# Spacing instructions ahead of the bias-spreading shuffles in the expert loop on the vector engine

A Trainium2 kernel in raw Bass, reviewed for correctness before it was run.

## The reference

~~~python
import jax, jax.numpy as jnp
from jax import lax
import numpy as np
D_MODEL = 1024
BATCH = 1
SEQ = 512
DEPTH = 1
CHUNK = 64
POOL_WIDTH = 512
POOL_WINDOWS = (2, 4, 8, 16)
POOL_GROUPS = len(POOL_WINDOWS)
POOL_GROUP_DIM = POOL_WIDTH // POOL_GROUPS
MLSTM_WIDTH = 1024
MLSTM_HEADS = 4
MLSTM_HEAD_DIM = MLSTM_WIDTH // MLSTM_HEADS
CONV_WIDTH = 4
N_BRANCHES = 2
SPLITS = (POOL_WIDTH,
          POOL_WIDTH + MLSTM_WIDTH,
          POOL_WIDTH + 2 * MLSTM_WIDTH,
          POOL_WIDTH + 3 * MLSTM_WIDTH,
          POOL_WIDTH + 3 * MLSTM_WIDTH + 2 * MLSTM_HEADS)
IN_COLS = SPLITS[-1] + N_BRANCHES * D_MODEL
N_EXPERTS = 32
TOP_K = 4
D_FF = D_MODEL
SWIGLU_ALPHA = 1.702
SWIGLU_LIMIT = 7.0
EXPERT_BLOCK = 128
LN_EPS = 1e-5
DEEPNORM_ALPHA = (2.0 * DEPTH) ** 0.25
DEEPNORM_BETA = (8.0 * DEPTH) ** -0.25
kernel_name = 'hybrid_pool_mlstm_moe_encoder'
def layer_norm(x, g, b):
    xf = x.astype(jnp.float32)
    mu = xf.mean(-1, keepdims=True)
    var = jnp.square(xf - mu).mean(-1, keepdims=True)
    return ((xf - mu) * lax.rsqrt(var + LN_EPS) * g + b).astype(x.dtype)
def pool_mixer(p, w_pool, b_pool, ls_pool):
    B, S, _ = p.shape
    pf = p.astype(jnp.float32)
    cs = jnp.pad(jnp.cumsum(pf, axis=1), ((0, 0), (1, 0), (0, 0)))
    t = jnp.arange(S)
    outs = []
    for gi, w in enumerate(POOL_WINDOWS):
        sl = slice(gi * POOL_GROUP_DIM, (gi + 1) * POOL_GROUP_DIM)
        csg = cs[:, :, sl]
        start = jnp.maximum(t + 1 - w, 0)
        win_sum = csg[:, 1:] - csg[:, start]
        cnt = jnp.minimum(t + 1, w).astype(jnp.float32)[None, :, None]
        outs.append(win_sum / cnt - pf[:, :, sl])
    pooled = jnp.stack(outs, axis=2).astype(p.dtype)
    mixed = jnp.einsum('bsgc,gcd->bsgd', pooled, w_pool).reshape(B, S, POOL_WIDTH) + b_pool
    return mixed * ls_pool
def causal_depthwise_conv(u, w, b):
    C = u.shape[-1]
    y = lax.conv_general_dilated(u, w[:, None, :].astype(u.dtype), window_strides=(1,),
                                 padding=[(CONV_WIDTH - 1, 0)],
                                 dimension_numbers=('NWC', 'WIO', 'NWC'),
                                 feature_group_count=C)
    return y + b
def mlstm_chunkwise(q, k, v, i_pre, f_pre):
    B, H, S, Dh = q.shape
    nc = S // CHUNK
    def to_chunks(a):
        return jnp.moveaxis(a.reshape(B, H, nc, CHUNK, *a.shape[3:]), 2, 0)
    log_f = jax.nn.log_sigmoid(f_pre)
    xs = (to_chunks(q), to_chunks(k), to_chunks(v), to_chunks(i_pre), to_chunks(log_f))
    causal = jnp.tril(jnp.ones((CHUNK, CHUNK), dtype=bool))
    def step(carry, inp):
        C, n, m = carry
        qc, kc, vc, ic, lfc = inp
        b = jnp.cumsum(lfc, axis=-1)
        d_log = jnp.where(causal, b[..., :, None] - b[..., None, :] + ic[..., None, :], -jnp.inf)
        m_inter = b + m[..., None]
        m_t = jnp.maximum(m_inter, d_log.max(-1))
        w_intra = jnp.exp(d_log - m_t[..., None])
        s = jnp.einsum('bhtd,bhsd->bhts', qc, kc) * w_intra
        w_inter = jnp.exp(m_inter - m_t)
        num = (jnp.einsum('bhts,bhse->bhte', s, vc)
               + w_inter[..., None] * jnp.einsum('bhed,bhtd->bhte', C, qc))
        den = s.sum(-1) + w_inter * jnp.einsum('bhd,bhtd->bht', n, qc)
        h = num / jnp.maximum(jnp.abs(den), jnp.exp(-m_t))[..., None]
        g = b[..., -1]
        w_log = g[..., None] - b + ic
        m_new = jnp.maximum(g + m, w_log.max(-1))
        decay = jnp.exp(g + m - m_new)
        w_state = jnp.exp(w_log - m_new[..., None])
        C_new = decay[..., None, None] * C + jnp.einsum('bhse,bhsd->bhed', vc * w_state[..., None], kc)
        n_new = decay[..., None] * n + jnp.einsum('bhs,bhsd->bhd', w_state, kc)
        return (C_new, n_new, m_new), h
    init = (jnp.zeros((B, H, Dh, Dh), jnp.float32),
            jnp.zeros((B, H, Dh), jnp.float32),
            jnp.zeros((B, H), jnp.float32))
    _, h = lax.scan(step, init, xs)
    return jnp.moveaxis(h, 0, 2).reshape(B, H, S, Dh)
def hybrid_mixer(xn, w_in, conv_w, conv_b, w_q, w_k, b_if, mh_gain, w_pool, b_pool, ls_pool,
                 w_branch_pool, w_branch_mlstm, w_out):
    B, S, _ = xn.shape
    H, Dh = MLSTM_HEADS, MLSTM_HEAD_DIM
    proj = xn @ w_in
    p, u, v, o_pre, if_pre, gates = jnp.split(proj, list(SPLITS), axis=-1)
    y_pool = pool_mixer(p, w_pool, b_pool, ls_pool) @ w_branch_pool
    uc = jax.nn.silu(causal_depthwise_conv(u, conv_w, conv_b)).reshape(B, S, H, Dh)
    q = jnp.einsum('bshd,hde->bhse', uc, w_q) * (Dh ** -0.5)
    k = jnp.einsum('bshd,hde->bhse', uc, w_k)
    vh = v.reshape(B, S, H, Dh).transpose(0, 2, 1, 3)
    gif = (if_pre + b_if).astype(jnp.float32)
    i_pre = gif[..., :H].transpose(0, 2, 1)
    f_pre = gif[..., H:].transpose(0, 2, 1)
    h = mlstm_chunkwise(q.astype(jnp.float32), k.astype(jnp.float32), vh.astype(jnp.float32), i_pre, f_pre)
    h = h.transpose(0, 2, 1, 3)
    mu = h.mean(-1, keepdims=True)
    var = jnp.square(h - mu).mean(-1, keepdims=True)
    hn = ((h - mu) * lax.rsqrt(var + LN_EPS)).reshape(B, S, MLSTM_WIDTH) * mh_gain
    h_out = (jax.nn.sigmoid(o_pre.astype(jnp.float32)) * hn).astype(xn.dtype)
    y_mlstm = h_out @ w_branch_mlstm
    g = jax.nn.sigmoid(gates.astype(jnp.float32)).reshape(B, S, N_BRANCHES, D_MODEL).astype(xn.dtype)
    merged = g[:, :, 0] * y_pool + g[:, :, 1] * y_mlstm
    return merged @ w_out
def clamped_swiglu(h):
    x_glu, x_lin = h[..., ::2], h[..., 1::2]
    x_glu = jnp.minimum(x_glu, SWIGLU_LIMIT)
    x_lin = jnp.clip(x_lin, -SWIGLU_LIMIT, SWIGLU_LIMIT)
    return x_glu * jax.nn.sigmoid(SWIGLU_ALPHA * x_glu) * (x_lin + 1.0)
def moe_ffn(x, w_router, b_router, w_e1, b_e1, w_e2, b_e2):
    B, S, D = x.shape
    T = B * S
    xt = x.reshape(T, D)
    logits = (xt @ w_router + b_router).astype(jnp.float32)
    top_val, top_idx = lax.top_k(logits, TOP_K)
    gate = jax.nn.softmax(top_val, axis=-1).astype(x.dtype)
    A = T * TOP_K
    e_flat = top_idx.reshape(A).astype(jnp.int32)
    tok_flat = jnp.arange(A, dtype=jnp.int32) // TOP_K
    g_flat = gate.reshape(A)
    order = jnp.argsort(e_flat, stable=True)
    e_sorted = e_flat[order]
    counts = jnp.zeros((N_EXPERTS,), jnp.int32).at[e_flat].add(1)
    padded = (counts + EXPERT_BLOCK - 1) // EXPERT_BLOCK * EXPERT_BLOCK
    start = jnp.cumsum(counts) - counts
    padded_end = jnp.cumsum(padded)
    padded_start = padded_end - padded
    rank = jnp.arange(A, dtype=jnp.int32) - start[e_sorted]
    dest = padded_start[e_sorted] + rank
    n_rows = -(-(A + N_EXPERTS * (EXPERT_BLOCK - 1)) // EXPERT_BLOCK) * EXPERT_BLOCK
    n_blocks = n_rows // EXPERT_BLOCK
    row_tok = jnp.zeros((n_rows,), jnp.int32).at[dest].set(tok_flat[order])
    row_gate = jnp.zeros((n_rows,), x.dtype).at[dest].set(g_flat[order])
    block_e = jnp.minimum(
        jnp.searchsorted(padded_end, jnp.arange(n_blocks, dtype=jnp.int32) * EXPERT_BLOCK, side='right'),
        N_EXPERTS - 1).astype(jnp.int32)
    x_rows = xt[row_tok].reshape(n_blocks, EXPERT_BLOCK, D)
    def expert_block(args):
        xb, e = args
        hb = xb @ w_e1[e] + b_e1[e]
        return clamped_swiglu(hb) @ w_e2[e] + b_e2[e]
    y_rows = lax.map(expert_block, (x_rows, block_e)).reshape(n_rows, D)
    y = jnp.zeros((T, D), x.dtype).at[row_tok].add(y_rows * row_gate[:, None])
    return y.reshape(B, S, D)
def setup_inputs(seed: int = 0) -> dict:
    key = jax.random.key(seed)
    ks = jax.random.split(key, 32)
    f32 = jnp.float32
    L, D, H = DEPTH, D_MODEL, MLSTM_HEADS
    def nrm(k, shape, scale):
        return jax.random.normal(k, shape, f32) * scale
    b_if = jnp.concatenate([
        nrm(ks[8], (L, H), 0.1),
        jnp.broadcast_to(jnp.linspace(3.0, 6.0, H, dtype=f32), (L, H)) + nrm(ks[9], (L, H), 0.1)], axis=-1)
    return {
        'x': nrm(ks[0], (BATCH, SEQ, D), 1.0),
        'ln0_g': 1.0 + nrm(ks[1], (D,), 0.02),
        'ln0_b': nrm(ks[2], (D,), 0.02),
        'w_in': nrm(ks[3], (L, D, IN_COLS), D ** -0.5),
        'conv_w': nrm(ks[4], (L, CONV_WIDTH, MLSTM_WIDTH), CONV_WIDTH ** -0.5),
        'conv_b': nrm(ks[5], (L, MLSTM_WIDTH), 0.02),
        'w_q': nrm(ks[6], (L, H, MLSTM_HEAD_DIM, MLSTM_HEAD_DIM), MLSTM_HEAD_DIM ** -0.5),
        'w_k': nrm(ks[7], (L, H, MLSTM_HEAD_DIM, MLSTM_HEAD_DIM), MLSTM_HEAD_DIM ** -0.5),
        'b_if': b_if,
        'mh_gain': 1.0 + nrm(ks[10], (L, MLSTM_WIDTH), 0.02),
        'w_pool': nrm(ks[11], (L, POOL_GROUPS, POOL_GROUP_DIM, POOL_GROUP_DIM), POOL_GROUP_DIM ** -0.5),
        'b_pool': nrm(ks[12], (L, POOL_WIDTH), 0.02),
        'ls_pool': 1.0 + nrm(ks[13], (L, POOL_WIDTH), 0.02),
        'w_branch_pool': nrm(ks[14], (L, POOL_WIDTH, D), POOL_WIDTH ** -0.5),
        'w_branch_mlstm': nrm(ks[15], (L, MLSTM_WIDTH, D), MLSTM_WIDTH ** -0.5),
        'w_out': nrm(ks[16], (L, D, D), D ** -0.5 * DEEPNORM_BETA),
        'ln1_g': 1.0 + nrm(ks[17], (L, D), 0.02),
        'ln1_b': nrm(ks[18], (L, D), 0.02),
        'w_router': nrm(ks[19], (L, D, N_EXPERTS), D ** -0.5),
        'b_router': nrm(ks[20], (L, N_EXPERTS), 0.01),
        'w_e1': nrm(ks[21], (L, N_EXPERTS, D, 2 * D_FF), D ** -0.5),
        'b_e1': nrm(ks[22], (L, N_EXPERTS, 2 * D_FF), 0.02),
        'w_e2': nrm(ks[23], (L, N_EXPERTS, D_FF, D), D_FF ** -0.5 * DEEPNORM_BETA),
        'b_e2': nrm(ks[24], (L, N_EXPERTS, D), 0.02),
        'ln2_g': 1.0 + nrm(ks[25], (L, D), 0.02),
        'ln2_b': nrm(ks[26], (L, D), 0.02),
    }
def reference(x, ln0_g, ln0_b, w_in, conv_w, conv_b, w_q, w_k, b_if, mh_gain, w_pool, b_pool, ls_pool,
              w_branch_pool, w_branch_mlstm, w_out, ln1_g, ln1_b, w_router, b_router, w_e1, b_e1,
              w_e2, b_e2, ln2_g, ln2_b):
    h = layer_norm(x, ln0_g, ln0_b)
    for l in range(DEPTH):
        mix = hybrid_mixer(h, w_in[l], conv_w[l], conv_b[l], w_q[l], w_k[l], b_if[l], mh_gain[l],
                           w_pool[l], b_pool[l], ls_pool[l], w_branch_pool[l], w_branch_mlstm[l], w_out[l])
        h = layer_norm(DEEPNORM_ALPHA * h + mix, ln1_g[l], ln1_b[l])
        ffn = moe_ffn(h, w_router[l], b_router[l], w_e1[l], b_e1[l], w_e2[l], b_e2[l])
        h = layer_norm(DEEPNORM_ALPHA * h + ffn, ln2_g[l], ln2_b[l])
    return h
_drawn_inputs = setup_inputs
def setup_inputs(seed=0):
    import zlib
    import numpy as np
    out = dict(_drawn_inputs(seed))
    spreads = {}
    factors = {'conv_b': 6.122,
     'mh_gain': 18.121,
     'b_pool': 4.089,
     'ls_pool': 16.832,
     'b_router': 3.82,
     'b_e1': 8.0,
     'b_e2': 6.422,
     'ln2_g': 22.238,
     'ln2_b': 22.134}
    for name, (base, spread) in spreads.items():
        noise = np.random.default_rng([zlib.crc32(name.encode()), seed]).standard_normal(out[name].shape)
        drawn = base * np.exp(spread * noise) if base else spread * noise
        out[name] = __import__('jax').numpy.asarray(drawn.astype(out[name].dtype))
    for name, factor in factors.items():
        out[name] = (out[name] * factor).astype(out[name].dtype)
    return out
~~~

## The kernel before

This version failed with a data race:

~~~text
RaceCondition: Single-core race (core 0)
WRITE(rest) without proper synchronization with prior op READ(rest) which is DVE instruction #751, but this WRITE is only synchronized with DVE instructions through #750.
Prior Instruction I-1953 : DVE TensorTensor wait:S[y_stored]>=R[DVE_tmp_1950] out=[dt.float32@rest_set+10240:[[12288, 128], [1, 1024]]] in=[dt.float32@ps_set+2048:[[4096, 128], [1, 1024]], dt.float32@rest_set+4352:[[12288, 128], [0, 4], [1, 256]]] op=AluOpType.add  update:S[y_ready]++1
Current Instruction I-1963 : DVE StreamShuffle wait:S[b2_landed]>=R[DVE_tmp_1960] out=[dt.float32@rest_set+4352:[[12288, 128], [1, 256]]] in=[dt.float32@rest_set+4096:[[12288, 128], [1, 256]]] mask=(0, 0, 0, 0, 0, 0, 0, 0, 0, 0, 0, 0, 0, 0, 0, 0, 0, 0, 0, 0, 0, 0, 0, 0, 0, 0, 0, 0, 0, 0, 0, 0)  update:S[b2_spread]++1
~~~

Parts that the change does not touch are left out, as marked.

~~~python
from contextlib import ExitStack
import concourse.bass as bass
from concourse import mybir
F32 = mybir.dt.float32
U32 = mybir.dt.uint32
I32 = mybir.dt.int32
ALU = mybir.AluOpType
ACT = mybir.ActivationFunctionType
X_AXIS = mybir.AxisListType.X
P = 128
BANK = 512
def build_program(nc, A, out):
    _, S, D = A["x"].shape
    NT = S // P
    KD = D // P
    _, TAPS, MW = A["conv_w"].shape
    _, H, DH, _ = A["w_q"].shape
    _, PG, PGD, _ = A["w_pool"].shape
    PW = PG * PGD
    _, _, E = A["w_router"].shape
    FF = A["w_e2"].shape[2]
    KF = FF // P
    MC = MW // P
    CHANNEL_ROWS = (TAPS + 2) * MC + 2 * PG
    EC = DH // P
    TOPK = 4
    LN_EPS = 1e-5
    DEEP_ALPHA = 2.0 ** 0.25
    GLU_ALPHA = 1.702
    GLU_LIMIT = 7.0
    COL_P, COL_U, COL_V, COL_O = 0, PW, PW + MW, PW + 2 * MW
    COL_IF = PW + 3 * MW
    COL_G = COL_IF + 2 * H
    PANEL = 2 * P
    RING = 4
    WINDOWS = [2 ** (g + 1) for g in range(PG)]
    PAD = WINDOWS[-1]
    CPAD = TAPS - 1
    UST = S + CPAD + 1
    PST = S + PAD
    VW = DH + 1
    W_COLS = NT * S - P * NT * (NT - 1) // 2
    CAP = P
    ROUNDS = S // CAP
    N_ITER = ROUNDS * E
    NO_TOKEN = 1 << 20
    CG = 4
    TB = P // CG
    NB = CAP // TB
    HW_ = 2 * FF // CG
    YW = D // CG
# ... lines 52 to 56 left out
    x1_dram = nc.dram_tensor("x1_rows", (S, D), F32, kind="Internal").ap()
    y_dram = nc.dram_tensor("expert_rows", (S, TOPK, D), F32, kind="Internal").ap()
    y_quarters = y_dram.rearrange("t k (g n) -> (t k g) n", g=CG)
    with ExitStack() as ctx:
        def sb(name, cols, dt=F32, parts=P):
            return ctx.enter_context(nc.sbuf_tensor(name, [parts, cols], dt))
        def sem(name):
            return ctx.enter_context(nc.semaphore(name))
# ... lines 65 to 68 left out
        XT_AT = D
        B1_AT = XT_AT + KD * CAP
        B2_AT = B1_AT + 2 * FF
        HID_AT = B2_AT + D
        HID_COLS = NB * HW_ // 2
        Y_AT = HID_AT + 5 * HID_COLS
        REST_COLS = max(Y_AT + NB * YW, RING * KD * PANEL + MC * S)
# ... lines 76 to 91 left out
        inv_cnt = sb("inv_cnt", PAD)
        stat = sb("stat", 96)
        wr = sb("w_router_sb", KD * E)
        br = sb("b_router_sb", E)
# ... lines 96 to 121 left out
        U_AT = KD * S
        V_AT = U_AT + MC * UST
        MIX_AT = V_AT + NT * H * VW
        P_AT = MIX_AT + PG * S
        Q_AT = P_AT + PG * PST
        K_AT = Q_AT + EC * S
        QK_AT = Q_AT + PG * S
        TMP_AT = QK_AT + 2 * H * EC * DH
        SIG_O_AT = TMP_AT + W_COLS
        assert SIG_O_AT + S <= W1_COLS + W2_COLS + P and P_AT + KD * D <= TMP_AT
        UC_AT = RING * KD * PANEL
        MERGE_ROWS = 2 * KD + PG + MC
# ... lines 134 to 156 left out
        m_row = m_line[0:H, :]
        tile_stats = cut(stat, 0, NT, 16)
        var_all, rstd_all, newton_all = (tile_stats[:, :, c:c + 1] for c in (13, 14, 15))
        SLOTS_AT = N_ITER + 2
        FLOAT_AT = SLOTS_AT + NB * N_ITER
        SPREAD_AT = FLOAT_AT + N_ITER
        IOTA_AT = SPREAD_AT + NB * P
# ... lines 164 to 172 left out
        F_AT = 32
# ... lines 174 to 195 left out
        ps = ctx.enter_context(nc.psum_tensor("ps", [P, 8, BANK], F32))
# ... lines 197 to 300 left out
        PANELS = ([("v", COL_V + PANEL * n, n) for n in range(H)]
# ... lines 302 to 304 left out
        V_ORDER = [NT * (h0 + h) + i for h0 in range(0, H, 2) for i in range(NT) for h in range(2)]
# ... lines 306 to 313 left out
        PANEL_LAST = ([("v", NT * n + NT - 1) for n in range(H)] + [("p", 2 * n + 1) for n in range(PW // PANEL)]
                      + [("u", 2 * n + 1) for n in range(MW // PANEL)] + [("o", 2 * n + 1) for n in range(MW // PANEL)])
        S_AT = [(2, 0), (3, 0), (4, 0), (4, 256)]
# ... lines 317 to 319 left out
        W_AT = [S * j - P * j * (j - 1) // 2 for j in range(NT)]
# ... lines 321 to 400 left out
        def _(pool):
# ... lines 402 to 427 left out
            for g in range(CG):
                step(nc.gpsimd.memset(quarter[TB * g:TB * (g + 1), :], float(g)))
            nc.gpsimd.memset(stat[:, 67:68], 0.0).then_inc(consts_made, 1)
            for g in range(PG):
                pool.wait_ge(gemm_out, at[("p", g)] + 1)
# ... lines 433 to 497 left out
        def _(act):
# ... lines 499 to 503 left out
            def rstd(n):
                s0 = 16 * (n % 4)
                act.wait_ge(var_ready, n + 1)
                step(act.activation(stat[:, s0 + 14:s0 + 15], stat[:, s0 + 13:s0 + 14], ACT.Ln))
                act.activation(stat[:, s0 + 14:s0 + 15], stat[:, s0 + 14:s0 + 15], ACT.Exp, scale=-0.5).then_inc(rstd_ready, 1)
            def take(what, dst, func=ACT.Copy, scale=1.0):
                n = at[what]
# ... lines 511 to 648 left out
        def _(dve):
# ... lines 650 to 655 left out
            def piece_statistics(n, a, src):
                s0 = 16 * (n % 4)
                step(nc.vector.bn_stats(stat[:, s0 + 6 * a:s0 + 6 * a + 6], src))
            def close_statistics(n, pieces):
                s0 = 16 * (n % 4)
                step(nc.vector.bn_aggr(stat[:, s0 + 12:s0 + 14], stat[:, s0:s0 + 6 * pieces]))
                nc.vector.tensor_scalar(stat[:, s0 + 13:s0 + 14], stat[:, s0 + 13:s0 + 14], LN_EPS, None, ALU.add).then_inc(var_ready, 1)
            def statistics(n, src, width):
                pieces = max(1, width // BANK)
# ... lines 665 to 668 left out
            def newton(n):
                s0 = 16 * (n % 4)
                var, y, q = stat[:, s0 + 13:s0 + 14], stat[:, s0 + 14:s0 + 15], stat[:, s0 + 15:s0 + 16]
                dve.wait_ge(rstd_ready, n + 1)
                step(nc.vector.scalar_tensor_tensor(out=q, in0=y, scalar=var, in1=y, op0=ALU.mult, op1=ALU.mult))
                step(nc.vector.tensor_scalar(q, q, -0.5, 1.5, ALU.mult, ALU.add))
                step(nc.vector.tensor_tensor(y, y, q, ALU.mult))
                return y
            def layer_norm_center(n, t):
                s0 = 16 * (n % 4)
                step(nc.vector.scalar_tensor_tensor(out=t, in0=t, scalar=stat[:, s0 + 12:s0 + 13], in1=gain[:], op0=ALU.subtract, op1=ALU.mult))
            def layer_norm_scale(n, t, done):
                y = newton(n)
                nc.vector.scalar_tensor_tensor(out=t, in0=t, scalar=y, in1=bias[:], op0=ALU.mult, op1=ALU.add).then_inc(done, 1)
            for i in range(NT):
                dve.wait_ge(x_landed[i], 16)
                t = X0v[:, i, :]
                statistics(NORM0 + i, t, D)
                if i == 0:
                    dve.wait_ge(ln_landed, 32)
                layer_norm_center(NORM0 + i, t)
                layer_norm_scale(NORM0 + i, t, h0_ready)
            dve.wait_ge(if_done, 2)
            dve.wait_ge(small_landed, 16 * 7)
            dve.wait_ge(log_ready, 1)
            step(nc.vector.tensor_scalar(t1_row, ps[F_AT:F_AT + H, 3, :], gate_b[F_AT:F_AT + H, 1:2], 0.0, ALU.add, ALU.min))
            step(nc.vector.tensor_tensor(t1_row, t1_row, t0_row, ALU.subtract))
            dve.wait_ge(consts_made, 2)
            step(nc.vector.tensor_tensor_scan(f_row, ones[F_AT:F_AT + H, 0:S], t1_row, 0.0, ALU.mult, ALU.add))
            step(nc.vector.scalar_tensor_tensor(out=a_row, in0=ps[0:H, 2, :], scalar=gate_b[0:H, 0:1], in1=f_row, op0=ALU.add, op1=ALU.subtract))
            step(nc.vector.tensor_tensor_scan(m_row, ones[0:H, 0:S], a_row, 0.0, ALU.mult, ALU.max))
            nc.vector.tensor_tensor(em_row, f_row, m_row, ALU.add).then_inc(tot_ready, 1)
            dve.wait_ge(chan_ready, 1)
            r_b, r_g, r_bp, r_ls = TAPS * MC, (TAPS + 1) * MC, (TAPS + 2) * MC, (TAPS + 2) * MC + PG
            for c in range(MC):
                dve.wait_ge(gemm_out, at[("u", c)] + 1)
                for j in range(TAPS):
                    src = uT[:, c, j:j + S]
                    tap = chan[:, MC * j + c:MC * j + c + 1]
                    if j == 0:
                        step(nc.vector.tensor_scalar(ucT[:, c, :], src, tap, chan[:, r_b + c:r_b + c + 1], ALU.mult, ALU.add))
                        continue
                    ins = nc.vector.scalar_tensor_tensor(out=ucT[:, c, :], in0=src, scalar=tap, in1=ucT[:, c, :], op0=ALU.mult, op1=ALU.add)
                    if j == TAPS - 1:
                        ins.then_inc(conv_ready, 1)
                    else:
                        step(ins)
            dve.wait_ge(rows_tr, 1)
            nc.vector.tensor_copy(cols[:], ps[:, 2, 0:NT * 2 * H]).then_inc(cols_ready, 1)
            for g in range(PG):
                dve.wait_ge(mix_done, g + 1)
                nc.vector.tensor_scalar(mixT[:, g, :], ps[:, 4 + g, :], chan[:, r_bp + g:r_bp + g + 1], chan[:, r_ls + g:r_ls + g + 1],
                                        ALU.add, ALU.mult).then_inc(mixT_ready, 1)
            dve.wait_ge(cols_ready, 1)
            def head_args(h):
                dve.wait_ge(mb_done, h + 1)
                for j in range(NT):
                    if h >= 1:
                        dve.wait_ge(p_ready, NT * (h - 1) + j + 1)
                    nc.vector.tensor_scalar(wtmp[:, W_AT[j]:W_AT[j] + S - P * j], ps[:, 5, P * j:S], colv[:, j, h:h + 1], 0.0,
                                            ALU.subtract, ALU.max).then_inc(arg_ready, 1)
            def head_p(h):
                if h >= 2:
                    dve.wait_ge(pv_done, NT * (h - 1))
                dve.wait_ge(sc_done, h + 1)
                for j in range(NT):
                    dve.wait_ge(w_ready, NT * h + j + 1)
                    w = wtmp[:, W_AT[j]:W_AT[j] + S - P * j]
                    step(nc.vector.tensor_tensor(w[:, 0:P], w[:, 0:P], tri[:], ALU.mult))
                    b, c0 = S_AT[j]
                    nc.vector.tensor_tensor(Pm[h % 2][:, j, P * j:S], ps[:, b, c0:c0 + S - P * j], w, ALU.mult).then_inc(p_ready, 1)
            def head_norm(h):
                for i in range(NT):
                    n = NT * h + i
                    dve.wait_ge(pv_done, n + 1)
                    acc_ps = ps[:, 6 + n % 2, 0:VW]
                    step(nc.vector.tensor_scalar(stat[:, 64:65], acc_ps[:, DH:VW], -1.0, colv[:, i, H + h:H + h + 1], ALU.mult, ALU.max))
                    step(nc.vector.tensor_tensor(stat[:, 64:65], acc_ps[:, DH:VW], stat[:, 64:65], ALU.max))
                    step(nc.vector.reciprocal(stat[:, 65:66], stat[:, 64:65]))
                    if h >= 1 and i == 0:
                        dve.wait_ge(gemm_done, at[("tr", EC * h - 1)] + 1)
                    nc.vector.tensor_scalar(hnv[:, i, :], acc_ps[:, 0:DH], stat[:, 65:66], None, ALU.mult).then_inc(num_read, 1)
                    dve.wait_ge(num_read, n + 1)
                    step(nc.vector.bn_stats(tile_stats[:, i, 0:6], hnv[:, i, :]))
                    step(nc.vector.bn_aggr(tile_stats[:, i, 12:14], tile_stats[:, i, 0:6]))
                nc.vector.tensor_scalar(var_all, var_all, LN_EPS, None, ALU.add).then_inc(var_ready, 1)
                dve.wait_ge(rstd_ready, NORM_H + h + 1)
                step(nc.vector.tensor_tensor(newton_all, rstd_all, rstd_all, ALU.mult))
                step(nc.vector.tensor_tensor(newton_all, newton_all, var_all, ALU.mult))
                step(nc.vector.tensor_scalar(newton_all, newton_all, -0.5, 1.5, ALU.mult, ALU.add))
                step(nc.vector.tensor_tensor(rstd_all, rstd_all, newton_all, ALU.mult))
                for i in range(NT):
                    nc.vector.tensor_scalar(hnv[:, i, :], hnv[:, i, :], tile_stats[:, i, 12:13], tile_stats[:, i, 14:15],
                                            ALU.subtract, ALU.mult).then_inc(hn_ready, 1)
            def head_out(h):
                for c in range(EC):
                    m = EC * h + c
                    dve.wait_ge(gemm_out, at[("tr", m)] + 1)
                    dve.wait_ge(gemm_out, at[("o", m)] + 1)
                    nc.vector.scalar_tensor_tensor(out=hnT[:, m, 0:S], in0=hnT[:, m, 0:S], scalar=chan[:, r_g + m:r_g + m + 1],
                                                   in1=sig_o[c], op0=ALU.mult, op1=ALU.mult).then_inc(hout_ready, 1)
            head_args(0)
            head_p(0)
            for h in range(H):
                if h + 1 < H:
                    head_args(h + 1)
                    head_p(h + 1)
                if h >= 1:
                    head_out(h - 1)
                head_norm(h)
            head_out(H - 1)
            for m in range(KD):
                dve.wait_ge(gate_ready, m + 1)
                dve.wait_ge(y_done, m + 1)
                b = 4 if m % 2 == 0 else 0
                g = sig[:, m % 2, :]
                step(nc.vector.tensor_tensor(g, g, ps[:, b:b + 2, :].rearrange("p b t -> p (b t)"), ALU.mult))
                nc.vector.tensor_tensor(mergedT[:, m, :], g[:, 0:S], g[:, BANK:BANK + S], ALU.add).then_inc(merged_ready, 1)
            topv, topiv, tf, gw = cut(top, 0, NT, 8), cut(topi, 0, NT, 8), cut(topf, 0, NT, TOPK), cut(gatew, 0, NT, TOPK)
            oh = cut(onehot, 0, NT, TOPK, E)
            experts = iota_e[:].rearrange("p (a e) -> p a e", a=1)
            def top_experts(i):
                lg = logits[:, E * i:E * (i + 1)]
                dve.wait_ge(logits_done, i + 1)
                step(nc.vector.tensor_tensor(lg, ps[:, 6, E * i:E * (i + 1)], br[:], ALU.add))
                step(nc.vector.max(topv[:, i, :], lg))
                step(nc.vector.max_index(topiv[:, i, :], topv[:, i, :], lg))
                step(nc.vector.tensor_copy(tf[:, i, :], topiv[:, i, 0:TOPK]))
                step(nc.vector.tensor_tensor(oh[:, i], experts.broadcast_to([P, TOPK, E]),
                                             tf[:, i, :].rearrange("p (k a) -> p k a", a=1).broadcast_to([P, TOPK, E]), ALU.is_equal))
                nc.vector.tensor_reduce(mask[:, E * i:E * (i + 1)].rearrange("p (e a) -> p e a", a=1), oh[:, i].rearrange("p k e -> p e k"),
                                        X_AXIS, ALU.add).then_inc(mask_ready, 1)
            def places(i):
                dve.wait_ge(rank_done, i + 1)
                rk, rt, ri = (v[:, E * i:E * (i + 1)] for v in (rank, rtmp, rint))
                rp = ps[:, 7, E * i:E * (i + 1)]
                step(nc.vector.tensor_scalar(ri, rp, 1.0 / TB, 0.5 / TB - 0.5, ALU.mult, ALU.add))
                step(nc.vector.tensor_scalar(rt, ri, float(1 - NB * TB), None, ALU.mult))
                step(nc.vector.scalar_tensor_tensor(out=rk, in0=rp, scalar=float(NB), in1=rt, op0=ALU.mult, op1=ALU.add))
                nc.vector.tensor_scalar(ri, rp, 1.0 / CAP, 0.5 / CAP - 0.5, ALU.mult, ALU.add).then_inc(rank_read, 1)
                dve.wait_ge(rank_read, i + 1)
                step(nc.vector.tensor_copy(rt, ri))
                step(nc.vector.scalar_tensor_tensor(out=rk, in0=rt, scalar=float(-NB), in1=rk, op0=ALU.mult, op1=ALU.add))
                step(nc.vector.scalar_tensor_tensor(out=rt, in0=rt, scalar=float(E), in1=iota_e[:], op0=ALU.mult, op1=ALU.add))
                for what, into in ((rk, place), (rt, itern)):
                    step(nc.vector.tensor_tensor(chosen, oh[:, i], what.rearrange("p (a e) -> p a e", a=1).broadcast_to([P, TOPK, E]), ALU.mult))
                    step(nc.vector.tensor_reduce(into[:, TOPK * i:TOPK * (i + 1)].rearrange("p (k a) -> p k a", a=1), chosen, X_AXIS, ALU.add))
                if i == 0:
                    dve.wait_ge(dispatch_consts, 1)
                for n in range(TOPK * i, TOPK * (i + 1)):
                    nc.vector.tensor_scalar(place_oh[:, n, :], iota_row, place[:, n:n + 1], None, ALU.is_equal).then_inc(pos_ready, 1)
                    nc.vector.tensor_scalar(iter_oh[:, n, :], iota_row, itern[:, n:n + 1], slot_id[:, n:n + 1], ALU.is_equal, ALU.mult).then_inc(pos_ready, 1)
            def layer_norm_1(i):
                t = X0v[:, i, :]
                for n in range(D // BANK):
                    dve.wait_ge(wo_done, 2 * i + n + 1)
                    half = t[:, BANK * n:BANK * (n + 1)]
                    nc.vector.scalar_tensor_tensor(out=half, in0=half, scalar=DEEP_ALPHA, in1=ps[:, 2 + 2 * (i % 2) + n, :],
                                                   op0=ALU.mult, op1=ALU.add).then_inc(wo_read, 1)
                    dve.wait_ge(wo_read, 2 * i + n + 1)
                    piece_statistics(NORM1 + i, n, half)
                    if n == 0 and i >= 1:
                        top_experts(i - 1)
                close_statistics(NORM1 + i, D // BANK)
                layer_norm_center(NORM1 + i, t)
                layer_norm_scale(NORM1 + i, t, x1_ready)
            dve.wait_ge(ln1_landed, 32)
            dve.wait_ge(router_landed, 32)
            for i in range(NT):
                layer_norm_1(i)
                if i >= 1:
                    places(i - 1)
            top_experts(NT - 1)
            places(NT - 1)
            dve.wait_ge(slots_done, 1)
            nc.vector.tensor_scalar(slots_f, ps[:, 2, 0:N_ITER], float(NO_TOKEN), None, ALU.add).then_inc(slots_read, 1)
            dve.wait_ge(slots_read, 1)
            nc.vector.tensor_scalar(idx_table[:, 0:N_ITER], slots_f, 1.0 / TOPK, -0.375, ALU.mult, ALU.add).then_inc(tables_ready, 1)
            dve.wait_ge(counted, 1)
            step(nc.vector.tensor_reduce(cnt[:, E:E + 1], ps[:, 3, 0:E], X_AXIS, ALU.max))
            step(nc.vector.memset(cnt[:, E + 1:E + 2], 0.0))
            for r in range(1, ROUNDS):
                step(nc.vector.tensor_scalar(cnt[:, E + 2:E + 3], cnt[:, E:E + 1], float(CAP * r), float(E), ALU.is_gt, ALU.mult))
                step(nc.vector.tensor_tensor(cnt[:, E + 1:E + 2], cnt[:, E + 1:E + 2], cnt[:, E + 2:E + 3], ALU.add))
            blocksv = cut(blocks, 0, ROUNDS, E)
            for r in range(ROUNDS):
                step(nc.vector.tensor_scalar(blocksv[0:1, r, :], ps[0:1, 3, 0:E], 1.0 / TB, (0.5 * (TB - 1) - CAP * r) / TB, ALU.mult, ALU.add))
            step(nc.vector.tensor_scalar(blocks[0:1, :], blocks[0:1, :], 1.0, float(NB), ALU.max, ALU.min))
            nc.vector.tensor_copy(more_iter[0:1, :], cnt[0:1, E + 1:E + 2]).then_inc(iter_ready, 1)
            dve.wait_ge(spread_done, 1)
            nc.vector.tensor_scalar(slot_table.rearrange("p (n b) -> p b n", b=NB), ps[:, 5, :].rearrange("p (b n) -> p b n", b=NB),
                                    float(CG), quarter[:, 0:1], ALU.mult, ALU.add).then_inc(tables_ready, 1)
            nc.vector.tensor_tensor(gw, topv[:, :, 0:TOPK], topv[:, :, 0:1].broadcast_to([P, NT, TOPK]), ALU.subtract).then_inc(dist_ready, 1)
            dve.wait_ge(router_exp, 1)
            gs = cut(gsum, 0, NT, 1)
            step(nc.vector.tensor_reduce(gs, gw, X_AXIS, ALU.add))
            step(nc.vector.reciprocal(gs, gs))
            step(nc.vector.tensor_tensor(gw, gw, gs.broadcast_to([P, NT, TOPK]), ALU.mult))
            dve.wait_ge(iter_ready, 1)
            n_it = dve.snap(dve.value_load(more_iter[0:1, 0:1], min_val=0, max_val=(ROUNDS - 1) * E) + E)
            same_lane = [0] * TB
            def spread_b1(it1):
                dve.wait_ge(b1_landed, 16 * it1)
                nc.vector.stream_shuffle(b1_all, b1_raw, same_lane).then_inc(b1_spread, 1)
            def spread_b2(it):
                dve.wait_ge(b2_landed, 16 * it)
                nc.vector.stream_shuffle(b2_all, b2_raw, same_lane).then_inc(b2_spread, 1)
            def swiglu(it1, first=False):
                dve.wait_ge(w1_used, it1 * KD)
                dve.wait_ge(b1_spread, it1)
                pair = ps[:, 0:NB, :].rearrange("p b (n two) -> p b n two", two=2)
                b1_pair = b1_all.rearrange("p (a n two) -> p a n two", a=1, two=2).broadcast_to([P, NB, HW_ // 2, 2])
                nc.vector.tensor_tensor(gS, pair[:, :, :, 0], b1_pair[:, :, :, 0], ALU.add).then_inc(glu_biased, 1)
                dve.wait_ge(glu_biased, it1)
                nc.vector.tensor_scalar(gS, gS, GLU_LIMIT, None, ALU.min).then_inc(glu_ready, 1)
                nc.vector.tensor_tensor(lS, pair[:, :, :, 1], b1_pair[:, :, :, 1], ALU.add).then_inc(h_read, 1)
                dve.wait_ge(h_read, it1)
                nc.vector.tensor_scalar(lS, lS, GLU_LIMIT, -GLU_LIMIT, ALU.min, ALU.max).then_inc(lin_clipped, 1)
                dve.wait_ge(lin_clipped, it1)
                nc.vector.scalar_tensor_tensor(out=lS, in0=lS, scalar=1.0, in1=gS, op0=ALU.add, op1=ALU.mult).then_inc(lin_ready, 1)
                dve.wait_ge(lin_ready, it1)
                dve.wait_ge(sig_ready, it1)
                if not first:
                    dve.wait_ge(act_tr, it1 - 1)
                nc.vector.tensor_tensor(aS.rearrange("p b a n -> p b (a n)"), lS, sS, ALU.mult).then_inc(act_ready, 1)
            def take_y(it, first=False):
                dve.wait_ge(w2_used, it * (KF // 2))
                dve.wait_ge(b2_spread, it)
                if not first:
                    dve.wait_ge(y_stored, 16 * NB * it - 16 * NB)
                nc.vector.tensor_tensor(yS, ps[:, 4:6, :].rearrange("p a (b n) -> p (a b) n", n=YW),
                                        b2_all.rearrange("p (a n) -> p a n", a=1).broadcast_to([P, NB, YW]), ALU.add).then_inc(y_ready, 1)
            nc.vector.memset(stat[:, 66:67], 0.0).then_inc(y_ready, 1)
            for n in range(TOPK * NT):
                i, k = n // TOPK, n % TOPK
                nc.vector.tensor_scalar(gate_diag[:, n, :], ident[:], gw[:, i, k:k + 1], None, ALU.mult).then_inc(diags_ready, 1)
            spread_b1(1)
            swiglu(1, first=True)
            spread_b2(1)
            spread_b1(2)
            swiglu(2)
            take_y(1, first=True)
            with dve.Fori(2, n_it) as it:
                spread_b1(it + 1)
                swiglu(it + 1)
                spread_b2(it)
                take_y(it)
            spread_b2(n_it)
            take_y(n_it)
            dve.wait_ge(ln2_landed, 32)
            for i in range(NT):
                t = X0v[:, i, :]
                dve.wait_ge(fourth_added, i + 1)
                for n in range(D // BANK):
                    dve.wait_ge(combined, 2 * i + n + 1)
                    half = t[:, BANK * n:BANK * (n + 1)]
                    nc.vector.tensor_tensor(half, half, ps[:, 2 * (i % 2) + n, :], ALU.add).then_inc(combined_read, 1)
                    dve.wait_ge(combined_read, 2 * i + n + 1)
                    piece_statistics(NORM2 + i, n, half)
                close_statistics(NORM2 + i, D // BANK)
                if i >= 1:
                    layer_norm_scale(NORM2 + i - 1, X0v[:, i - 1, :], out_ready)
                layer_norm_center(NORM2 + i, t)
            layer_norm_scale(NORM2 + NT - 1, X0v[:, NT - 1, :], out_ready)
        @block.tensor
        def _(pe):
            mm = nc.tensor.matmul
            pe.wait_ge(consts_made, 2)
            def bank_for(n):
                if n >= 2:
                    pe.wait_ge(gemm_out, n - 1)
                return n % 2
            def h0_transposes(i):
                pe.wait_ge(h0_ready, i + 1)
                if i >= 2:
                    pe.wait_ge(h0T_ready, i - 1)
                b = 4 + 2 * (i % 2)
                for k in range(KD):
                    last = nc.tensor.transpose(ps[:, b + k // 4, P * (k % 4):P * (k % 4 + 1)], X0v[:, i, P * k:P * (k + 1)], ident[:])
                last.then_inc(h0_tr, 1)
            def v_product(n):
                i, h = V_ORDER[n] % NT, V_ORDER[n] // NT
                pe.wait_ge(ring_landed[h], 16)
                b = bank_for(n)
                for k in range(KD):
                    last = mm(ps[:, b, 0:DH], h0T[:, k, P * i:P * (i + 1)], ring[:, h, k, :], start=(k == 0), stop=(k == KD - 1))
                last.then_inc(gemm_done, 1)
            h0_transposes(0)
            for i in range(NT):
                pe.wait_ge(h0T_ready, i + 1)
                v_product(2 * i)
                if i + 1 < NT:
                    h0_transposes(i + 1)
                else:
                    pe.wait_ge(small_landed, 16 * 7)
                    nc.tensor.transpose(ps[:, 3, 0:CHANNEL_ROWS], chan_rows[0:CHANNEL_ROWS, :], ident[0:CHANNEL_ROWS, 0:CHANNEL_ROWS]).then_inc(chan_tr, 1)
                v_product(2 * i + 1)
            for n in range(2 * NT, H * NT):
                v_product(n)
            pe.wait_ge(wif_landed, 16)
            pe.wait_ge(chan_ready, 1)
            wifv = cut(wif, 0, KD, 2 * H)
            for k in range(KD):
                for j in range(2):
                    last = mm(ps[F_AT * j:F_AT * j + H, 2 + j, :], wifv[:, k, H * j:H * (j + 1)], h0T[:, k, :], start=(k == 0), stop=(k == KD - 1))
                    if k == KD - 1:
                        last.then_inc(if_done, 1)
            n_out = H * NT
            for n in range(H, H + PW // PANEL + MW // PANEL):
                pe.wait_ge(ring_landed[n % RING], 16 * (n // RING + 1))
                slot = ring[:, n % RING]
                for c in range(2):
                    b = bank_for(n_out)
                    for k in range(KD):
                        last = mm(ps[:, b, :], slot[:, k, P * c:P * (c + 1)], h0T[:, k, :], start=(k == 0), stop=(k == KD - 1))
                    last.then_inc(gemm_done, 1)
                    n_out += 1
                if n == H + PW // PANEL + MW // PANEL - 1:
                    pe.wait_ge(tot_ready, 1)
                    pe.wait_ge(em_ready, 1)
                    for i in range(NT):
                        for j, r in enumerate((a_row, em_row)):
                            last = nc.tensor.transpose(ps[:, 2, 2 * H * i + H * j:2 * H * i + H * (j + 1)], r[:, P * i:P * (i + 1)], ident[0:H, 0:H])
                    last.then_inc(rows_tr, 1)
                    pe.wait_ge(wpool_landed, 16)
                    wpv = cut(wpool, 0, PG, PGD)
                    for g in range(PG):
                        pe.wait_ge(pooled_ready, g + 1)
                        mm(ps[:, 4 + g, :], wpv[:, g, :], pool_w[:, g, :], start=True, stop=True).then_inc(mix_done, 1)
            def head_qk(h):
                if h == 0:
                    pe.wait_ge(wqk_landed, 16 * 2 * H)
                pe.wait_ge(silu_ready, EC * (h + 1))
                n = at[("qk", 2 * EC * h)]
                for j in range(2):
                    for e in range(EC):
                        b = bank_for(n)
                        for c in range(EC):
                            last = mm(ps[:, b, :], wqk[:, 2 * h + j, c, P * e:P * (e + 1)], ucT[:, EC * h + c, :], start=(c == 0), stop=(c == EC - 1))
                        last.then_inc(gemm_done, 1)
                        n += 1
                if h >= 1:
                    pe.wait_ge(arg_ready, NT * h)
                else:
                    pe.wait_ge(mixT_ready, PG)
                mm(ps[:, 5, :], cut(head_sel, 0, H, P)[0:H, h, :], m_row, start=True, stop=True).then_inc(mb_done, 1)
                pe.wait_ge(gemm_out, n)
                if h >= 1:
                    pe.wait_ge(p_ready, NT * h)
                else:
                    pe.wait_ge(cols_ready, 1)
                for j in range(NT):
                    b, c0 = S_AT[j]
                    for e in range(EC):
                        last = mm(ps[:, b, c0:c0 + S - P * j], kT[:, e, P * j:P * (j + 1)], qT[:, e, P * j:S], start=(e == 0), stop=(e == EC - 1))
                last.then_inc(sc_done, 1)
            def head_pv(h):
                for i in range(NT):
                    n = NT * h + i
                    pe.wait_ge(p_ready, n + 1)
                    if n >= 2:
                        pe.wait_ge(num_read, n - 1)
                    for j in range(i + 1):
                        last = mm(ps[:, 6 + n % 2, 0:VW], Pm[h % 2][:, j, P * i:P * (i + 1)], v_sb[:, j, h, :], start=(j == 0), stop=(j == i))
                    last.then_inc(pv_done, 1)
            def head_tr(h):
                pe.wait_ge(hn_ready, NT * (h + 1))
                for c in range(EC):
                    b = bank_for(at[("tr", EC * h + c)])
                    for i in range(NT):
                        last = nc.tensor.transpose(ps[:, b, P * i:P * (i + 1)], hnv[:, i, P * c:P * (c + 1)], ident[:])
                    last.then_inc(gemm_done, 1)
            def branch_gates(m):
                gb = 2 if m % 2 == 0 else 6
                pe.wait_ge(merge_landed[m % 2], 64 * (m // 2 + 1))
                if m >= 2:
                    pe.wait_ge(merged_ready, m - 1)
                if m == 1:
                    pe.wait_ge(num_read, H * NT)
                if m == 0:
                    pe.wait_ge(p_ready, H * NT)
                for j in range(2):
                    for k in range(KD):
                        last = mm(ps[:, gb + j, :], merge_w[m % 2][:, KD * j + k, :], h0T[:, k, :], start=(k == 0), stop=(k == KD - 1))
                last.then_inc(gate_done, 1)
            def pool_product(m):
                if m == 0:
                    pe.wait_ge(mixT_ready, PG)
                    pe.wait_ge(p_ready, H * NT)
                for k in range(PG):
                    mm(ps[:, 4 if m % 2 == 0 else 0, :], merge_w[m % 2][:, 2 * KD + k, :], mixT[:, k, :], start=(k == 0), stop=(k == PG - 1))
            def mlstm_product(m):
                if m == 0:
                    pe.wait_ge(hout_ready, MC)
                for k in range(MC):
                    last = mm(ps[:, 5 if m % 2 == 0 else 1, :], merge_w[m % 2][:, 2 * KD + PG + k, :], hnT[:, k, 0:S], start=(k == 0), stop=(k == MC - 1))
                last.then_inc(y_done, 1)
            head_qk(0)
            for h in range(H):
                if h + 1 < H:
                    head_qk(h + 1)
                else:
                    branch_gates(0)
                if h >= 1:
                    head_tr(h - 1)
                n = PW // PANEL + MW // PANEL + H + h
                pe.wait_ge(ring_landed[n % RING], 16 * (n // RING + 1))
# ... lines 1076 to 1251 left out
NAMES = ["x", "ln0_g", "ln0_b", "w_in", "conv_w", "conv_b", "w_q", "w_k", "b_if", "mh_gain", "w_pool", "b_pool", "ls_pool",
         "w_branch_pool", "w_branch_mlstm", "w_out", "ln1_g", "ln1_b", "w_router", "b_router", "w_e1", "b_e1", "w_e2", "b_e2",
         "ln2_g", "ln2_b"]
def kernel(**inputs):
# ... lines 1256 to 1260 left out
    for name in NAMES:
        a = np.ascontiguousarray(inputs[name])
        arrays[f"in_{name}"] = a
        aps[name] = nc.dram_tensor(f"in_{name}", a.shape, mybir.dt.from_np(a.dtype), kind="ExternalInput").ap()
    shape = inputs["x"].shape
    out = nc.dram_tensor("out_rows", shape, F32, kind="ExternalOutput").ap()
# ... lines 1267 to 1270 left out
~~~

## The change

The previous version raced where the last `take_y` of the loop reads `b2_all` and the shuffle of `spread_b2(n_it)` after the loop overwrites it as the very next vector instruction. The change puts a one-column `memset` of a scratch column between the landing wait and the shuffle, in both `spread_b1` and `spread_b2`. No shuffle then directly follows the instruction whose operand it replaces. Arithmetic, layout and semaphore totals stay as they were.

~~~diff
--- before.py
+++ after.py
@@ -868,11 +868,13 @@
             n_it = dve.snap(dve.value_load(more_iter[0:1, 0:1], min_val=0, max_val=(ROUNDS - 1) * E) + E)
             same_lane = [0] * TB
             def spread_b1(it1):
                 dve.wait_ge(b1_landed, 16 * it1)
+                nc.vector.memset(stat[:, 68:69], 0.0)
                 nc.vector.stream_shuffle(b1_all, b1_raw, same_lane).then_inc(b1_spread, 1)
             def spread_b2(it):
                 dve.wait_ge(b2_landed, 16 * it)
+                nc.vector.memset(stat[:, 68:69], 0.0)
                 nc.vector.stream_shuffle(b2_all, b2_raw, same_lane).then_inc(b2_spread, 1)
             def swiglu(it1, first=False):
                 dve.wait_ge(w1_used, it1 * KD)
                 dve.wait_ge(b1_spread, it1)
~~~

## The check

The check is the build for the chip, then a run in the instruction-level simulator with its race detector on. The run must end, and the outputs must be finite and agree with the reference within bounds. The ways it can end:

A. it passes
B. a data race: two accesses to the same memory (SBUF, PSUM or DRAM) that nothing orders, a PSUM bank conflict among them
C. a semaphore race: a wait that different increments can meet, or an increment or clear that is not ordered with a wait and can change what the wait sees
D. deadlock or hang: instructions wait on each other for ever, whether the build finds the cycle, the simulator stops, or the run times out
E. NaN or inf turns up in an output or on the way
F. wrong values: finite, but they differ from the reference by more than the check allows
G. a read of memory that was never written or still holds another tile's data, or an access out of bounds
H. the build refuses the kernel: no space, an operand or instruction that the hardware rules do not allow, or a check of the builder such as low-precision accumulation
I. the chip stops the program with an error

## The review, before the run

**Reported edge.** `take_y(it)` reads `b2_all` (rest columns 4352..4607). Inside the loop the next writer is `spread_b2(it + 1)`, with `spread_b1` and a whole `swiglu` in between. Their waits on `b1_spread`, `glu_biased`, `h_read`, `lin_clipped` and `lin_ready` are met by later vector instructions, so that read is covered.

After the loop `take_y(n_it - 1)` (#751) is followed at once by `spread_b2(n_it)`. The only wait there is `dve.wait_ge(b2_landed, 16 * it)`.

**What the spacer changes.** The tail is now:
- #750: shuffle
- #751: `take_y`
- #752: `memset(stat[:, 68:69])`
- #753: shuffle

The memset increments nothing and waits on nothing of the vector engine. `y_ready`, the semaphore that marks #751 complete, is still not waited on by this engine.

**Where "through #750" came from.** There are two readings:
- An implicit rule that an instruction is ordered behind the one two places earlier. The spacer then moves the bound to #751 and the race closes.
- Semaphores alone. `take_y` contains `dve.wait_ge(b2_spread, it)`, met by shuffle #750, so 750 is exactly what explicit waits give. The bound then stays at 750 and #753 still races with #751.

The second reading fits the code better. The detector flagged a write after a read on one in-order engine, which suggests plain semaphore clocks rather than a pipeline-depth model.

The visible vector code also never relies on distance. `dve.wait_ge(cols_ready, 1)` stands although four `mixT` instructions separate the copy from its reader, and dependent chains use `step` or a wait on their own increment.

The Trainium skill's VectorE page does report that one intervening instruction removed a stale same-engine read on silicon. That is a chip measurement of read-after-write, not a statement of what the detector accepts.

**The scratch column.** `spread_b2(1)` and `spread_b1(2)` are adjacent, giving memset, shuffle, memset, shuffle. The two memsets write the same `stat[:, 68:69]`, and no visible wait between them is tied to the first. If only semaphores count, this is a fresh write-after-write pair before the loop, possibly reported before the tail.

In the loop, successive memsets are separated by `dve.wait_ge(b1_spread, it1)` or `dve.wait_ge(b2_spread, it)`, so those are ordered.

**Checked and found safe.**
- Column 68 is in range (`stat` has 96). Visible uses are 0..63 and 64, 65, 66, 67. Hidden scalar-engine code could use it, but that is unlikely.
- The landing wait now precedes the memset. The shuffle follows in the same in-order queue, so the DMA data is still ordered before it.
- `b1_all` rewrite: its last reader is the `lS` add, covered by `dve.wait_ge(h_read, it1)`.
- `lS` rewrite after the `aS` product: the next `swiglu` waits on `b1_spread`, a later vector instruction.
- `yS` reuse: `y_stored` is waited on at `16 * NB * (it - 1)`.
- Counts: `spread_b1` runs for 1, 2, then 3..n_it. `spread_b2` runs for 1, then 2..n_it-1, then n_it. Each totals n_it, and the memsets touch no semaphore, so no new deadlock or semaphore race.
- Layout: raw at 4096 and spread at 4352, each 256 wide, are disjoint and below `HID_AT` = 5120. Lane 0 of each 32-partition group feeds its group.
- Numerics are untouched; an fp32 `[128, 1]` memset in SBUF is an ordinary operand.

**Least trusted place.** The tail `take_y(n_it - 1)` into `spread_b2(n_it)`, together with the adjacent memsets before the loop. A sound repair would wait on the reader's completion. `y_ready` starts one ahead because of the `stat[:, 66:67]` memset, so `dve.wait_ge(y_ready, it)` in `spread_b2` covers `take_y(it - 1)`. The layer norm after the loop was also not reached by the earlier run.

Chances: A 33%, B 59%, C 1%, D 1%, E 1%, F 2%, G 1%, H 1%, I 1%.

Forecast: B.

## The result

The version failed with a data race.

~~~text
RaceCondition: Single-core race (core 0)
WRITE(stat) without proper synchronization with prior op WRITE(stat) which is DVE instruction #474, but this WRITE is only synchronized with DVE instructions through #472.
Prior Instruction I-1894 : DVE Memset wait:S[b2_landed]>=16 out=[dt.float32@stat_set+68:[[96, 128], [1, 1]]] mode=Const constant=0 
Current Instruction I-1897 : DVE Memset wait:S[b1_landed]>=32 out=[dt.float32@stat_set+68:[[96, 128], [1, 1]]] mode=Const constant=0 
~~~

## The repair

A later version passed the same check. Against the failing version:

~~~diff
--- before.py
+++ after.py
@@ -866,20 +866,21 @@
             step(nc.vector.tensor_tensor(gw, gw, gs.broadcast_to([P, NT, TOPK]), ALU.mult))
             dve.wait_ge(iter_ready, 1)
             n_it = dve.snap(dve.value_load(more_iter[0:1, 0:1], min_val=0, max_val=(ROUNDS - 1) * E) + E)
             same_lane = [0] * TB
             def spread_b1(it1):
                 dve.wait_ge(b1_landed, 16 * it1)
                 nc.vector.memset(stat[:, 68:69], 0.0)
                 nc.vector.stream_shuffle(b1_all, b1_raw, same_lane).then_inc(b1_spread, 1)
             def spread_b2(it):
+                dve.wait_ge(y_ready, it)
                 dve.wait_ge(b2_landed, 16 * it)
-                nc.vector.memset(stat[:, 68:69], 0.0)
+                nc.vector.memset(stat[:, 69:70], 0.0)
                 nc.vector.stream_shuffle(b2_all, b2_raw, same_lane).then_inc(b2_spread, 1)
             def swiglu(it1, first=False):
                 dve.wait_ge(w1_used, it1 * KD)
                 dve.wait_ge(b1_spread, it1)
                 pair = ps[:, 0:NB, :].rearrange("p b (n two) -> p b n two", two=2)
                 b1_pair = b1_all.rearrange("p (a n two) -> p a n two", a=1, two=2).broadcast_to([P, NB, HW_ // 2, 2])
                 nc.vector.tensor_tensor(gS, pair[:, :, :, 0], b1_pair[:, :, :, 0], ALU.add).then_inc(glu_biased, 1)
                 dve.wait_ge(glu_biased, it1)
                 nc.vector.tensor_scalar(gS, gS, GLU_LIMIT, None, ALU.min).then_inc(glu_ready, 1)
~~~

## Why

**The fault.** The change adds the same line to both helpers:

`nc.vector.memset(stat[:, 68:69], 0.0)`

Neither copy increments a semaphore. Before the loop the helpers are called back to back, `spread_b2(1)` then `spread_b1(2)`. The vector engine therefore runs memset, shuffle, memset, shuffle, and both memsets write column 68 of `stat`.

**How the message arises.** `swiglu(1, first=True)` comes just before. Its last wait on this engine's own work is `dve.wait_ge(lin_ready, it1)`, met by the `scalar_tensor_tensor` into `lS`. The `aS` product then increments `act_ready`, which the vector code shown never waits on.

Counting back from the reported #474, the first memset (it carries the wait `S[b2_landed]>=16`), the `aS` product is #473 and the `lin_ready` instruction is #472. That is exactly "through #472".

Between the two memsets there is only shuffle #475, which increments `b2_spread`, and the wait on `b1_landed`. The vector engine first waits on `b2_spread` later, in `take_y(1)`. `b1_landed` tells of the bias landing and nothing of #474. So the second memset is unordered behind the first, and the tool reports a write after write.

**What this says of the spacer.** The second memset stands at least two places after #474, yet the bound stayed at #472. Distance in the instruction stream buys no order here.

In the tail, the shuffle of `spread_b2(n_it)` stands two places after `take_y(n_it - 1)`. By the same accounting the race of the earlier version was still there: `take_y` waits on `b2_spread`, which covers the shuffle before it but not `take_y` itself. This run stopped before the loop, so a report at the tail is not run.

**The repair.** Two lines matter.

- `nc.vector.memset(stat[:, 69:70], 0.0)` in `spread_b2` gives the two helpers different columns, which removes the reported overlap. Memsets of one column stay ordered. Between two `spread_b1` calls a `swiglu` waits on `b1_spread`, and between two `spread_b2` calls a `take_y` waits on `b2_spread`. Each count comes from a shuffle behind the memset.
- `dve.wait_ge(y_ready, it)` cures the race that started the work. The memset of `stat[:, 66:67]` puts `y_ready` at 1, and each `take_y` adds 1. The value `it` is reached when `take_y(it - 1)` has completed, which is the last reader of `b2_all`. For `it` = 1 the earlier memset already meets it, so nothing hangs.

Neither line replaces the other. With the wait alone, `y_ready` ≥ 1 says nothing of #474, and the memset pair would still conflict (not run). With the new column alone, the tail would still have only the `b2_spread` bound (not run).

The two memsets have no part in the cure. Without them, the `y_ready` wait should be enough (not run).

**Not settled.** The rule by which the detector orders instructions is inferred from two messages and the waits in the code. Lines that are left out could use columns 68 or 69, though the later version passed.

## On a chip

The reported pair should do no harm on a chip: both memsets write 0.0 and no code shown reads column 68. The tail race beneath it puts a shuffle over `b2_all` behind a reader with no completion wait. The Trainium skill's VectorE page measures stale same-engine read-after-write and calls the gap between instructions no data-visibility fence, but it gives no measurement for a write after a read, so harm there is not settled.

## The review in hindsight

The review forecast B and named the pair that was reported: "The two memsets write the same `stat[:, 68:69]`, and no visible wait between them is tied to the first." What decided it was reading "through #750" as the reach of `dve.wait_ge(b2_spread, it)` rather than as a pipeline depth. The run bears that out.

Three points were loose. "possibly reported before the tail" was too weak, since the pair stands before the loop and the tail after it, so under that reading it had to come first. The numbers "#752" and "#753" continue the old stream's count; the added memsets shift every later number.

The proposed `dve.wait_ge(y_ready, it)` was worked out correctly for the tail. It was called a sound repair without saying that, with both memsets kept on column 68, it leaves the other conflict in place: for `spread_b2(1)` it is met by the memset of column 66. The memsets also had to go, use separate columns or be ordered by a wait tied to the first or an explicit drain.

## What to carry to other kernels

When a race report names two instructions of one engine, check whether the later one stands behind a wait that cannot be met before the earlier one is done, such as a wait on the earlier one's own increment; an unrelated instruction between them adds no order that this detector counted. Any filler that writes memory is an access of its own, so list every place where two of them run with no wait tied to the first, calls before and after the loop included. To read "through #N", look among the waits and explicit drains before the access for the latest instruction of that engine that one of them proves done.
